# A change to a kernel

A Trainium2 kernel in Tile for eight cores. Each change is traced through the code before it is run; then its result is given, and at the end why.

## The inputs

From the reference program:

~~~python
D_MODEL = 1024
BATCH = 1
SEQ = 2048
DEPTH = 2
N_A_LAYERS = DEPTH // 2
N_B_LAYERS = DEPTH - N_A_LAYERS
GLA_HEADS = 4
GLA_KEY_DIM = D_MODEL // 2
GLA_VAL_DIM = D_MODEL
GLA_HEAD_K = GLA_KEY_DIM // GLA_HEADS
GLA_HEAD_V = GLA_VAL_DIM // GLA_HEADS
GLA_GATE_RANK = 16
GLA_GATE_NORMALIZER = 16.0
GLA_CHUNK = 64
GLA_SPLITS = [GLA_KEY_DIM, 2 * GLA_KEY_DIM, 2 * GLA_KEY_DIM + GLA_VAL_DIM, 2 * GLA_KEY_DIM + 2 * GLA_VAL_DIM]
GLA_IN_DIM = 2 * GLA_KEY_DIM + 2 * GLA_VAL_DIM + GLA_GATE_RANK
SB_HEADS = 16
SB_HEAD_DIM = D_MODEL // SB_HEADS
SB_WIDTH = SB_HEADS * SB_HEAD_DIM
SB_QBLOCK = 128
RMS_EPS = 1e-6
kernel_name = 'yoco_gla_stickbreaking_adaln'
_first_inputs = setup_float32
_narrow_inputs = setup_float32
~~~

The reference program's inputs, by name, type and shape, before any split over the cores:

~~~text
x: bfloat16 [1, 2048, 1024]
c: bfloat16 [1, 1024]
norm_gain: bfloat16 [2, 1024]
w_ada: bfloat16 [2, 1024, 3072]
b_ada: bfloat16 [2, 3072]
gla_w_in: bfloat16 [1, 1024, 3088]
gla_w_gk2: bfloat16 [1, 16, 512]
gla_b_gk: bfloat16 [1, 512]
gla_o_gain: bfloat16 [1, 256]
gla_w_out: bfloat16 [1, 1024, 1024]
kv_gain: bfloat16 [1024]
kv_w_ada: bfloat16 [1024, 2048]
kv_b_ada: bfloat16 [2048]
w_kv: bfloat16 [1024, 2048]
sb_w_in: bfloat16 [1, 1024, 2048]
sb_w_out: bfloat16 [1, 1024, 1024]
final_gain: bfloat16 [1024]
~~~

## The kernel

This version passes the check below.

~~~python
from concourse import mybir
import concourse.bass as bass
F = mybir.ActivationFunctionType
fp32 = mybir.dt.float32
bf = mybir.dt.bfloat16
ALU = mybir.AluOpType
G = [list(range(8))]
EPS = 1e-6
NEG = -30000.0
ALL = ("core_a", "core_b", "hbm")
SYNC = mybir.DependencyInfo(mybir.DependencyClass.Sync, mybir.DependencyReason.DATA)
NOSYNC = mybir.DependencyInfo(mybir.DependencyClass.NoSync, mybir.DependencyReason.DATA)
def input_shard_spec():
    return {
        "x": (None, ALL, None),
        "w_ada": (None, None, ALL),
        "b_ada": (None, ALL),
        "kv_w_ada": (None, ALL),
        "kv_b_ada": (ALL,),
    }
class Queue:
    def __init__(self, tc, eng):
        self.tc, self.eng, self.last = tc, eng, None
    def link(self, ins):
        if self.last is not None:
            self.tc.add_manual_dep(ins, self.last.name, NOSYNC, reason="engine order")
        self.last = ins
    def __getattr__(self, name):
        f = getattr(self.eng, name)
        def call(*a, **k):
            r = f(*a, **k)
            self.link(r.ins)
            return r
        return call
def kernel(tc, ins, outs):
    nc = tc.nc
    out = outs[0]
    pid = nc.sync.partition_id()
    x1_dram = nc.dram_tensor("x1_all", [2048, 1024], bf)
    V, A, PE, L = Queue(tc, nc.vector), Queue(tc, nc.scalar), Queue(tc, nc.tensor), Queue(tc, nc.gpsimd)
    mm = PE.matmul
    cm = []
    def enter(c):
        cm.append(c)
        return c.__enter__()
    P = enter(tc.sbuf_pool(name="persist", bufs=1))
    PA = enter(tc.psum_pool(name="psa", bufs=2))
    PB = enter(tc.psum_pool(name="psb", bufs=3))
    PO = enter(tc.psum_pool(name="pso", bufs=1))
    def psa(shape, dt=fp32):
        return PA.tile(shape, dt, tag="a", name="a")
    def psb(shape, dt=fp32):
        return PB.tile(shape, dt, tag="b", name="b")
    class Exchange:
        def __init__(self, shared, sems):
            self.c = tc.collective(replica_groups=G, shared_outs=shared, sems=sems)
            self.cc = self.c.__enter__()
            for i in self.cc.barrier_signals:
                L.link(i)
            self.sent = []
        def send(self, dst, src, sem=0, **k):
            self.sent.append((self.cc.sems[sem], self.cc.remote_dma_broadcast_einops(dst, src, remote_sem=self.cc.sems[sem], **k), dst))
            L.link(self.cc.last_trigger.ins)
            return self
        def close(self):
            for s, inc, dst in self.sent:
                self.cc.wait_inc(s, inc, acquire=[dst])
            self.c.__exit__(None, None, None)
            return self.cc
    def after(dma, cc):
        tc.add_manual_dep(dma.ins, cc.last_trigger.ins.name, SYNC, reason="load behind exchange")
    mhalf = P.tile([128, 1], fp32, name="mhalf")
    V.memset(mhalf[:], -0.5)
    def rstd_of(dst, acc, n):
        V.tensor_scalar(out=dst, in0=acc, scalar1=1.0 / n, scalar2=EPS, op0=ALU.mult, op1=ALU.add)
        L.tensor_tensor(out=dst, in0=dst, in1=mhalf[:].to_broadcast([128, dst.shape[-1]]), op=ALU.pow)
    wkvqg = {n: P.tile([128, 8, 128], bf, name=f"w_{n}") for n in "kvqg"}
    ws = {n: P.tile([128, 8, 128], bf, name=f"ws_{n}") for n in "kqgv"}
    wo2 = P.tile([128, 8, 1024], bf, name="wo2")
    fgain = {2: P.tile([128, 512], bf, name="fgain2"), 4: P.tile([128, 256], bf, name="fgain4")}
    gbc1 = P.tile([128, 1024], bf, name="gbc1")
    mods = P.tile([128, 64], fp32, name="mods")
    x1n = P.tile([128, 2, 1024], bf, name="x1n")
    bias = P.tile([128, 4], fp32, name="bias")
    bv = P.tile([1, 128], bf, name="bv")
    ones1 = P.tile([1, 128], bf, name="ones1")
    ident = P.tile([128, 128], bf, name="ident")
    negm = P.tile([128, 128], bf, name="negm")
    pair = {2: P.tile([128, 128], fp32, name="pair2"), 4: P.tile([128, 128], fp32, name="pair4")}
    with tc.sbuf_pool(name="s1", bufs=1) as S:
        pka = S.tile([34, 128], bf, name="pka")
        pkb = S.tile([12, 128], bf, name="pkb")
        wa = [S.tile([128, 8, 384], bf, name="wa0", tag="W1"), S.tile([128, 8, 384], bf, name="wa1", tag="W1"),
              S.tile([128, 8, 256], bf, name="wa2")]
        xt = S.tile([128, 2, 1024], bf, name="xt")
        q2 = nc.scalar
        q2.dma_start(out=pka[26:34, :], in_=ins["c"].rearrange("b (k p) -> (b k) p", p=128))
        q2.dma_start(out=pka[0:16, :], in_=ins["norm_gain"].rearrange("l (k p) -> (l k) p", p=128))
        nc.sync.dma_start(out=wa[0][:], in_=ins["w_ada"][0].rearrange("(k p) n -> p k n", p=128))
        q2.dma_start(out=pka[20:26, :], in_=ins["b_ada"].rearrange("l (k p) -> (l k) p", p=128))
        q2.dma_start(out=pka[16:20, :], in_=ins["gla_b_gk"].rearrange("l (k p) -> (l k) p", p=128))
        nc.sync.dma_start(out=xt[:], in_=ins["x"][0].rearrange("(j p) d -> p j d", p=128))
        win = ins["gla_w_in"][0].rearrange("(k p) n -> p k n", p=128)
        wgk = S.tile([128, 8, 16], bf, name="wgk")
        nc.sync.dma_start(out=wgk[:], in_=win[:, :, 3072:3088])
        wgk2 = S.tile([16, 512], bf, name="wgk2")
        nc.sync.dma_start(out=wgk2[:], in_=ins["gla_w_gk2"][0])
        wik = S.tile([128, 8, 512], bf, name="wik")
        nc.sync.dma_start(out=wik[:], in_=win[:, :, 512:1024])
        q2.dma_start(out=pkb[0:8, :], in_=ins["kv_gain"].rearrange("(k p) -> k p", p=128))
        q2.dma_start(out=pkb[8:10, :], in_=ins["gla_o_gain"].rearrange("l (k p) -> (l k) p", p=128))
        q2.dma_start(out=pkb[10:12, :], in_=ins["kv_b_ada"].rearrange("(k p) -> k p", p=128))
        sc = S.tile([128, 8], bf, name="sc")
        A.activation(out=sc[:, 0:1], in_=mhalf[:], func=F.Silu)
        wz = S.tile([128, 512], bf, name="wz")
        V.memset(wz[:], 0.0)
        V.memset(ones1[:], 1.0)
        L.memset(ident[:], 0.0)
        L.affine_select(out=ident[:], in_=ident[:], pattern=[[-1, 128]], compare_op=ALU.not_equal,
                        fill=1.0, base=0, channel_multiplier=1)
        rmask = S.tile([128, 16, 64], fp32, name="rmask", tag="F3")
        L.memset(rmask[:], 1.0)
        L.memset(rmask[:, :, 0:1], 0.0)
        rmask2 = S.tile([128, 4, 4], fp32, name="rmask2")
        L.memset(rmask2[:], 1.0)
        L.memset(rmask2[:, :, 0:1], 0.0)
        snd = S.tile([128, 8, 130], bf, name="snd")
        V.memset(snd[:], 0.0)
        pf = S.tile([128, 8, 128], fp32, name="pf")
        V.memset(pf[:, 0, :], 0.0)
        def warm(n):
            wp_ = psa([128, 1024])
            for i in range(n):
                mm(wp_[:, 0:512], wz[:, 0:128], wz[:], start=True, stop=True)
        warm(8)
        adag = S.tile([128, 8, 3], fp32, name="adag0")
        ex = Exchange([adag[:]], 1)
        acc0 = S.tile([128, 2], fp32, name="acc0")
        sqx = S.tile([128, 2, 1024], bf, name="sqx", tag="B1")
        rs0 = S.tile([128, 2], fp32, name="rs0")
        xn = S.tile([128, 2, 1024], bf, name="xn", tag="B2")
        V.scalar_tensor_tensor(out=sqx[:, 1, :], in0=xt[:, 1, :], scalar=1.0, in1=xt[:, 1, :], op0=ALU.mult, op1=ALU.mult,
                               accum_out=acc0[:, 1:2])
        A.activation(out=sqx[:, 0, :], in_=xt[:, 0, :], func=F.Square, accum_out=acc0[:, 0:1])
        pkaT = psb([128, 34], bf)
        PE.transpose(pkaT[:], pka[:], ident[0:34, 0:34])
        pkf = P.tile([128, 34], fp32, name="pkf")
        V.tensor_copy(out=pkf[:], in_=pkaT[:])
        A.activation(out=sc[:], in_=pkf[:, 26:34], func=F.Silu)
        rstd_of(rs0[:], acc0[:], 1024.0)
        def ada(adal, js, parts):
            adap = psb([128, len(js)])
            for i, j in enumerate(js):
                w, jj = (wa[0], j) if j < 3 else (wa[1], j - 3) if j < 6 else (wa[2], j - 6)
                for k in range(8):
                    mm(adap[:, i:i + 1], w[:, k, 128 * jj:128 * jj + 128], sc[:, k:k + 1], start=(k == 0), stop=(k == 7))
            i = 0
            for b in parts:
                n = b.shape[-1]
                V.tensor_tensor(out=adal[:, i:i + n], in0=adap[:, i:i + n], in1=b, op=ALU.add)
                i += n
        adal0 = S.tile([128, 3], fp32, name="adal0")
        ada(adal0, [0, 1, 2], [pkf[:, 20:23]])
        ex.send(adag[:], adal0[:], repeat="R p f -> S p R f")
        cc = ex.close()
        rcv = S.tile([128, 8, 130], bf, name="rcv")
        ex = Exchange([rcv[:]], 1)
        wiv = P.tile([128, 8, 1024], bf, name="wiv", tag="X0")
        after(nc.sync.dma_start(out=wiv[:], in_=win[:, :, 1024:2048]), cc)
        wiq = S.tile([128, 8, 512], bf, name="wiq")
        after(nc.sync.dma_start(out=wiq[:], in_=win[:, :, 0:512]), cc)
        wig = P.tile([128, 8, 1024], bf, name="wig", tag="X1")
        after(nc.sync.dma_start(out=wig[:], in_=win[:, :, 2048:3072]), cc)
        xTp = [psb([128, 4, 256], bf), psb([128, 4, 256], bf)]
        for j in range(2):
            V.tensor_scalar_mul(xn[:, j, :], xt[:, j, :], rs0[:, j:j + 1])
            for k in range(8):
                PE.transpose(xTp[k // 4][:, k % 4, 128 * j:128 * j + 128], xn[:, j, 128 * k:128 * k + 128], ident[:])
        warm(3)
        pkbT = psb([128, 12], bf)
        PE.transpose(pkbT[:], pkb[:], ident[0:12, 0:12])
        V.tensor_copy(out=mods[:, 0:24].rearrange("p (r j) -> p r j", j=3), in_=adag[:])
        a0 = S.tile([128, 8], fp32, name="a0")
        V.scalar_tensor_tensor(out=a0[:], in0=mods[:, 8:16], scalar=1.0, in1=pkf[:, 0:8], op0=ALU.add, op1=ALU.mult)
        hT = S.tile([128, 8, 256], bf, name="hT")
        for k in range(4):
            V.tensor_scalar(out=hT[:, k, :], in0=xTp[0][:, k, :], scalar1=a0[:, k:k + 1], scalar2=mods[:, k:k + 1],
                            op0=ALU.mult, op1=ALU.add)
            A.activation(out=hT[:, k + 4, :], in_=xTp[1][:, k, :], func=F.Identity, scale=a0[:, k + 4:k + 5], bias=mods[:, k + 4:k + 5])
        pkg = P.tile([128, 12], fp32, name="pkg")
        V.tensor_copy(out=pkg[:], in_=pkbT[:])
        nbgk = S.tile([128, 4], fp32, name="nbgk")
        V.tensor_scalar_mul(nbgk[:], pkf[:, 16:20], -1.0)
        gmask = S.tile([128, 2, 64], bf, name="gmask")
        L.memset(gmask[:], 1.0)
        gm2 = gmask[:].rearrange("p a b -> p (a b)")
        L.affine_select(out=gm2, in_=gm2, pattern=[[1, 128]], compare_op=ALU.is_ge, fill=0.0, base=0, channel_multiplier=-1)
        scm = S.tile([128, 8, 128], bf, name="scm")
        L.memset(scm[64:128, :, 0:64], 0.0)
        identf = S.tile([128, 128], fp32, name="identf")
        L.tensor_copy(out=identf[:], in_=ident[:])
        L.memset(negm[:], NEG)
        L.affine_select(out=negm[:], in_=negm[:], pattern=[[-1, 128]], compare_op=ALU.is_ge, fill=0.0, base=0, channel_multiplier=1)
        for n in (2, 4):
            L.memset(pair[n][:], 0.0)
            for base in range(128 // n - 128, 128, 128 // n):
                L.affine_select(out=pair[n][:], in_=pair[n][:], pattern=[[-1, 128]], compare_op=ALU.not_equal,
                                fill=1.0 / 1024, base=base, channel_multiplier=1)
        fl = lambda t: t[:].rearrange("p a b -> p (a b)")
        fl4 = lambda t: t[:].rearrange("p a b c -> p (a b c)")
        lr = psb([16, 256])
        for k in range(8):
            mm(lr[:], wgk[:, k, :], hT[:, k, :], start=(k == 0), stop=(k == 7))
        lrs = S.tile([16, 256], bf, name="lrs")
        V.tensor_copy(out=lrs[:], in_=lr[:])
        kp = psa([128, 4, 256])
        gkp = psa([128, 4, 256])
        for h in range(4):
            for k in range(8):
                mm(kp[:, h, :], wik[:, k, 128 * h:128 * h + 128], hT[:, k, :], start=(k == 0), stop=(k == 7))
            if h == 0:
                for hh in range(4):
                    mm(gkp[:, hh, :], wgk2[:, 128 * hh:128 * hh + 128], lrs[:], start=True, stop=True)
        spg = S.tile([128, 4, 256], fp32, name="spg", tag="F1")
        for h in range(4):
            A.activation(out=spg[:, h, :], in_=gkp[:, h, :], func=F.Softplus, scale=-1.0, bias=nbgk[:, h:h + 1])
        tick = S.tile([128, 1], fp32, name="tick")
        A.activation(out=tick[:], in_=spg[:, 3, 255:256], func=F.Exp, scale=-1.0)
        bs = S.tile([128, 16, 64], fp32, name="bs")
        V.tensor_tensor_scan(out=fl(bs), data0=fl(rmask), data1=fl(spg), initial=0.0, op0=ALU.mult, op1=ALU.add)
        bl = S.tile([128, 4, 4], fp32, name="bl")
        V.tensor_copy(out=fl(bl), in_=bs[:, :, 63])
        df = S.tile([128, 16, 64], fp32, name="df", tag="F2")
        V.tensor_tensor(out=df[:], in0=fl(bl).unsqueeze(2).to_broadcast([128, 16, 64]), in1=bs[:], op=ALU.subtract)
        ci = S.tile([128, 4, 4], fp32, name="ci")
        V.tensor_tensor_scan(out=fl(ci), data0=fl(rmask2), data1=fl(bl), initial=0.0, op0=ALU.mult, op1=ALU.add)
        ekt = S.tile([128, 4, 4, 64], bf, name="ekt", tag="K2")
        ek = S.tile([128, 4, 4, 64], bf, name="ek")
        eq = S.tile([128, 4, 256], bf, name="eq")
        dec = S.tile([128, 4, 4], fp32, name="dec")
        decP = S.tile([128, 4, 2], fp32, name="decP")
        ec = S.tile([128, 4, 4], fp32, name="ec")
        kT = S.tile([128, 4, 4, 64], bf, name="kT", tag="K1")
        A.copy(fl4(kT), fl(kp))
        A.activation(out=fl4(ekt), in_=fl(df), func=F.Exp, scale=-1.0 / 16)
        A.activation(out=fl(dec), in_=fl(bl), func=F.Exp, scale=-1.0 / 16)
        A.activation(out=fl(ec), in_=fl(ci), func=F.Exp, scale=-1.0 / 16)
        dec2 = dec[:].rearrange("p h (t c) -> p h t c", c=2)
        kmix = S.tile([128, 8, 2, 64], bf, name="kmix")
        kte = S.tile([128, 8, 2, 64], bf, name="kte", tag="K3")
        kT2 = kT[:].rearrange("p h (t c) i -> p (h t) c i", c=2)
        ekt2 = ekt[:].rearrange("p h (t c) i -> p (h t) c i", c=2)
        V.tensor_tensor(out=kmix[:, :, 0, :], in0=kT2[:, :, 0, :], in1=ekt2[:, :, 0, :], op=ALU.mult)
        V.tensor_tensor(out=kte[:, :, 1, :], in0=kT2[:, :, 1, :], in1=ekt2[:, :, 1, :], op=ALU.mult)
        V.tensor_tensor(out=kte[:, :, 0, :], in0=kmix[:, :, 0, :],
                        in1=dec2[:, :, :, 1].rearrange("p h t -> p (h t)").unsqueeze(2).to_broadcast([128, 8, 64]), op=ALU.mult)
        V.tensor_tensor(out=decP[:], in0=dec2[:, :, :, 0], in1=dec2[:, :, :, 1], op=ALU.mult)
        V.tensor_copy(out=snd[:, :, 128].rearrange("p (h e) -> p h e", e=2), in_=ec[:, :, 3:4].to_broadcast([128, 4, 2]))
        v = S.tile([128, 2, 1024], bf, name="v")
        ktn = S.tile([128, 8, 128], bf, name="ktn")
        sl = S.tile([128, 4, 256], bf, name="sl")
        def tok_proj(dst, w, tt, n):
            for k in range(8):
                mm(dst, hT[:, k, 128 * tt:128 * tt + 128], w[:, k, 512 * n:512 * n + 512], start=(k == 0), stop=(k == 7))
        def state(tt):
            ip = psa([128, 4, 256])
            for h in range(4):
                mm(ip[:, h, :], ktn[:, 2 * h + tt, :], v[:, tt, 256 * h:256 * h + 256], start=True, stop=True)
            return ip
        vp = psa([128, 1024])
        tok_proj(vp[:, 0:512], wiv, 0, 0)
        tok_proj(vp[:, 512:1024], wiv, 0, 1)
        A.copy(v[:, 0, :], vp[:])
        vp = [psb([128, 512]), psb([128, 512])]
        tok_proj(vp[0][:], wiv, 1, 0)
        A.copy(v[:, 1, 0:512], vp[0][:])
        ktp = psb([128, 8, 128], bf)
        for i in range(8):
            PE.transpose(ktp[:, i, :], kte[:, i, :, :].rearrange("p a b -> p (a b)"), ident[:])
        V.tensor_copy(out=ktn[:], in_=ktp[:])
        tok_proj(vp[1][:], wiv, 1, 1)
        ip = state(0)
        A.copy(fl(sl), fl(ip))
        V.tensor_copy(out=v[:, 1, 512:1024], in_=vp[1][:])
        ip = state(1)
        for h in range(4):
            V.scalar_tensor_tensor(out=snd[:, 2 * h:2 * h + 2, 0:128], in0=sl[:, h, :].rearrange("p (a b) -> p a b", a=2),
                                   scalar=decP[:, h, 1:2], in1=ip[:, h, :].rearrange("p (a b) -> p a b", a=2),
                                   op0=ALU.mult, op1=ALU.add)
        ex.send(rcv[:], snd[:], rearrange="R p S f -> S p R f")
        cc = ex.close()
        sin = S.tile([128, 8, 128], bf, name="sin")
        ex = Exchange([sin[:]], 1)
        after(nc.sync.dma_start(out=wa[1][:], in_=ins["w_ada"][1].rearrange("(k p) n -> p k n", p=128)), cc)
        after(nc.sync.dma_start(out=wa[2][:], in_=ins["kv_w_ada"].rearrange("(k p) n -> p k n", p=128)), cc)
        A.activation(out=fl4(ek), in_=fl(bs), func=F.Exp, scale=1.0 / 16)
        A.activation(out=fl(eq), in_=fl(bs), func=F.Exp, scale=-1.0 / 16)
        ek2 = ek[:].rearrange("p h (t c) i -> p (h t) c i", c=2)
        ke0 = S.tile([128, 8, 64], bf, name="ke0")
        V.tensor_tensor(out=kmix[:, :, 1, :], in0=kT2[:, :, 1, :], in1=ek2[:, :, 1, :], op=ALU.mult)
        V.tensor_tensor(out=ke0[:], in0=kT2[:, :, 0, :], in1=ek2[:, :, 0, :], op=ALU.mult)
        qp = psa([128, 4, 256])
        for h in range(4):
            for k in range(8):
                mm(qp[:, h, :], wiq[:, k, 128 * h:128 * h + 128], hT[:, k, :], start=(k == 0), stop=(k == 7))
        qT = S.tile([128, 4, 256], bf, name="qT")
        gcol0 = S.tile([128, 8, 128], fp32, name="gcol0", tag="F2")
        A.copy(gcol0[:], mods[:, 16:24].unsqueeze(2).to_broadcast([128, 8, 128]))
        A.mul(fl(qT), fl(qp), 128.0 ** -0.5)
        decf = S.tile([128, 8], fp32, name="decf")
        V.tensor_copy(out=decf[:], in_=rcv[:, :, 128])
        for r in range(7):
            V.scalar_tensor_tensor(out=pf[:, r + 1, :], in0=pf[:, r, :], scalar=decf[:, r:r + 1], in1=rcv[:, r, 0:128],
                                   op0=ALU.mult, op1=ALU.add)
        ret = S.tile([128, 8, 128], bf, name="ret", tag="K2")
        V.tensor_copy(out=ret[:], in_=pf[:])
        ex.send(sin[:], ret[:], rearrange="R p S f -> S p R f")
        cc = ex.close()
        adag1 = S.tile([128, 8, 5], fp32, name="adag1")
        ex = Exchange([adag1[:]], 1)
        wout = S.tile([128, 8, 1024], bf, name="wout")
        wo_ = ins["gla_w_out"][0].rearrange("(k p) n -> p k n", p=128)
        for n in range(2):
            after(nc.sync.dma_start(out=wout[:, :, 512 * n:512 * n + 512], in_=wo_[:, :, 512 * n:512 * n + 512]), cc)
        qe = S.tile([128, 8, 2, 64], bf, name="qe")
        V.tensor_tensor(out=fl4(qe), in0=fl(qT), in1=fl(eq), op=ALU.mult)
        qb = S.tile([128, 8, 2, 64], bf, name="qb")
        V.tensor_copy(out=qb[:, :, 0, :], in_=qe[:, :, 0, :])
        V.tensor_tensor(out=qb[:, :, 1, :], in0=qe[:, :, 1, :],
                        in1=dec2[:, :, :, 0].rearrange("p h t -> p (h t)").unsqueeze(2).to_broadcast([128, 8, 64]), op=ALU.mult)
        qs = S.tile([128, 4, 128], bf, name="qs")
        V.tensor_tensor(out=qs[:], in0=qb[:].rearrange("p (h t) c i -> p h t (c i)", t=2)[:, :, 1, :],
                        in1=decP[:, :, 0:1].to_broadcast([128, 4, 128]), op=ALU.mult)
        sg = S.tile([128, 2, 1024], bf, name="sg")
        def gproj(tt):
            gp = psa([128, 1024])
            tok_proj(gp[:, 0:512], wig, tt, 0)
            tok_proj(gp[:, 512:1024], wig, tt, 1)
            A.activation(out=sg[:, tt, :], in_=gp[:], func=F.Silu)
        def columns(dst, gcol):
            gbp = psa([128, 8, 128])
            for k in range(8):
                mm(gbp[:, k, :], gcol[:, k, :], identf[:], start=True, stop=True)
            A.copy(dst[:], fl(gbp))
        gproj(0)
        gbc0 = S.tile([128, 1024], bf, name="gbc0")
        columns(gbc0, gcol0)
        scp = psa([128, 8, 2, 64])
        for i in range(8):
            mm(scp[0:64, i, 0, :], ke0[:, i, :], qe[:, i, 0, :], start=True, stop=True)
            mm(scp[:, i, 1, :], kmix[:, i, :, :].rearrange("p a b -> p (a b)"), qe[:, i, 1, :], start=True, stop=True)
        scm4 = scm[:].rearrange("p a (c i) -> p a c i", c=2)
        V.tensor_tensor(out=scm4[0:64, :, 0, :], in0=scp[0:64, :, 0, :],
                        in1=gmask[0:64, 0, :].unsqueeze(1).to_broadcast([64, 8, 64]), op=ALU.mult)
        V.tensor_tensor(out=scm4[:, :, 1, :], in0=scp[:, :, 1, :],
                        in1=gmask[:, 1, :].unsqueeze(1).to_broadcast([128, 8, 64]), op=ALU.mult)
        adal1 = S.tile([128, 5], fp32, name="adal1")
        ada(adal1, [3, 4, 5, 6, 7], [pkf[:, 23:26], pkg[:, 10:12]])
        ex.send(adag1[:], adal1[:], repeat="R p f -> S p R f")
        cc = ex.close()
        wkv = ins["w_kv"].rearrange("(k p) n -> p k n", p=128)
        wsb = ins["sb_w_in"][0].rearrange("(k p) n -> p k n", p=128)
        after(nc.sync.dma_start(out=wkvqg["k"][:], in_=wkv[:, :, bass.ds(pid * 128, 128)]), cc)
        after(nc.sync.dma_start(out=wkvqg["q"][:], in_=wsb[:, :, bass.ds(pid * 128, 128)]), cc)
        after(nc.sync.dma_start(out=wkvqg["v"][:], in_=wkv[:, :, bass.ds(pid * 128 + 1024, 128)]), cc)
        after(nc.sync.dma_start(out=wkvqg["g"][:], in_=wsb[:, :, bass.ds(pid * 128 + 1024, 128)]), cc)
        after(nc.sync.dma_start(out=wo2[:], in_=ins["sb_w_out"][0].rearrange("(k p) n -> p k n", p=128)), cc)
        fg = ins["final_gain"]
        for n in (2, 4):
            R, cw = 128 // n, 1024 // n
            for j in range(n):
                after(nc.sync.dma_start(out=fgain[n][R * j:R * j + R, :], in_=fg[cw * j:cw * j + cw].partition_broadcast(R)), cc)
        sqo = S.tile([128, 2, 1024], bf, name="sqo", tag="B1")
        acco = S.tile([128, 8], fp32, name="acco")
        rso = S.tile([128, 8], fp32, name="rso")
        yn = S.tile([128, 2, 1024], bf, name="yn", tag="B2")
        yT = S.tile([128, 8, 256], bf, name="yT")
        acc1 = S.tile([128, 2, 2], fp32, name="acc1")
        rs1 = S.tile([128, 2], fp32, name="rs1")
        op = {}
        def o_tile(tt):
            op[tt] = psa([128, 1024])
            for h in range(4):
                hs = slice(256 * h, 256 * h + 256)
                sh = sin[:, 2 * h:2 * h + 2, :].rearrange("p a b -> p (a b)")
                mm(op[tt][:, hs], scm[:, 2 * h + tt, :], v[:, tt, hs], start=True, stop=False)
                qbt = qb[:, 2 * h + tt, :, :].rearrange("p a b -> p (a b)")
                if tt:
                    mm(op[tt][:, hs], qbt, sl[:, h, :], start=False, stop=False)
                    mm(op[tt][:, hs], qs[:, h, :], sh, start=False, stop=True)
                else:
                    mm(op[tt][:, hs], qbt, sh, start=False, stop=True)
            for h in range(4):
                hs = slice(256 * h, 256 * h + 256)
                A.activation(out=sqo[:, tt, hs], in_=op[tt][:, hs], func=F.Square, accum_out=acco[:, 4 * tt + h:4 * tt + h + 1])
            a4 = slice(4 * tt, 4 * tt + 4)
            rstd_of(rso[:, a4], acco[:, a4], 256.0)
        def o_norm(tt):
            for h in range(4):
                hs = slice(256 * h, 256 * h + 256)
                V.scalar_tensor_tensor(out=yn[:, tt, hs], in0=op[tt][:, hs], scalar=rso[:, 4 * tt + h:4 * tt + h + 1],
                                       in1=sg[:, tt, hs], op0=ALU.mult, op1=ALU.mult)
        def y_tile(tt):
            ts = slice(128 * tt, 128 * tt + 128)
            for e in range(2):
                yp = psb([128, 4, 128], bf)
                for h in range(4):
                    PE.transpose(yp[:, h, :], yn[:, tt, 256 * h + 128 * e:256 * h + 128 * e + 128], ident[:])
                dst = yT[:].rearrange("p (h e) t -> p h e t", e=2)[:, :, e, ts]
                if e:
                    V.tensor_scalar_mul(dst, yp[:], pkg[:, 9:10])
                else:
                    A.mul(dst, yp[:], pkg[:, 8:9])
        xg = [P.tile([128, 8, 8, 128], bf, name=f"xg{p}", tag=f"X{p}") for p in range(2)]
        xnn = S.tile([128, 2, 1024], bf, name="xnn", tag="B2")
        mix = S.tile([128, 2, 1024], bf, name="mix", tag="F1")
        xn2 = [P.tile([128, 8, 128], bf, name=f"xn2_{p}") for p in range(2)]
        wps = {}
        def w_out(tt, n):
            wps[tt, n] = psb([128, 512])
            for k in range(8):
                mm(wps[tt, n][:], yT[:, k, 128 * tt:128 * tt + 128], wout[:, k, 512 * n:512 * n + 512], start=(k == 0), stop=(k == 7))
        def x1_half(tt, n):
            ns = slice(512 * n, 512 * n + 512)
            V.tensor_tensor(out=mix[:, tt, ns], in0=wps[tt, n][:], in1=gbc0[:, ns], op=ALU.mult)
            V.tensor_tensor(out=x1n[:, tt, ns], in0=mix[:, tt, ns], in1=xt[:, tt, ns], op=ALU.add)
            A.activation(out=sqo[:, tt, ns], in_=x1n[:, tt, ns], func=F.Square, accum_out=acc1[:, tt, n:n + 1])
        def x1_norm(tt):
            V.tensor_tensor(out=rs1[:, tt:tt + 1], in0=acc1[:, tt, 0:1], in1=acc1[:, tt, 1:2], op=ALU.add)
            rstd_of(rs1[:, tt:tt + 1], rs1[:, tt:tt + 1], 1024.0)
            V.tensor_scalar_mul(xnn[:, tt, :], x1n[:, tt, :], rs1[:, tt:tt + 1])
            for e in range(2):
                tp = psb([128, 4, 128], bf)
                for k in range(4):
                    PE.transpose(tp[:, k, :], xnn[:, tt, 512 * e + 128 * k:512 * e + 128 * k + 128], ident[:])
                if e:
                    A.copy(xn2[tt][:, 4:8, :], tp[:])
                else:
                    V.tensor_copy(out=xn2[tt][:, 0:4, :], in_=tp[:])
        akv = S.tile([128, 8], fp32, name="akv")
        aq = S.tile([128, 8], fp32, name="aq")
        shb = S.tile([128, 2, 8], bf, name="shb")
        ex = Exchange([t[:] for t in xg] + [x1_dram[:, :]], 3)
        o_tile(0)
        gproj(1)
        o_norm(0)
        o_tile(1)
        y_tile(0)
        w_out(0, 0)
        o_norm(1)
        x1_half(0, 0)
        w_out(0, 1)
        y_tile(1)
        x1_half(0, 1)
        w_out(1, 0)
        x1_norm(0)
        ex.send(xg[0][:], xn2[0][:], sem=0, repeat="R p k t -> S p R k t")
        x1_half(1, 0)
        w_out(1, 1)
        V.tensor_copy(out=mods[:, 24:48].rearrange("p (r j) -> p r j", j=3), in_=adag1[:, :, 0:3])
        V.tensor_copy(out=mods[:, 48:64].rearrange("p (r j) -> p r j", j=2), in_=adag1[:, :, 3:5])
        V.scalar_tensor_tensor(out=akv[:], in0=mods[:, 56:64], scalar=1.0, in1=pkg[:, 0:8], op0=ALU.add, op1=ALU.mult)
        V.scalar_tensor_tensor(out=aq[:], in0=mods[:, 32:40], scalar=1.0, in1=pkf[:, 8:16], op0=ALU.add, op1=ALU.mult)
        V.tensor_copy(out=shb[:, 0, :], in_=mods[:, 48:56])
        V.tensor_copy(out=shb[:, 1, :], in_=mods[:, 24:32])
        gcol1 = S.tile([128, 8, 128], fp32, name="gcol1", tag="F2")
        A.copy(gcol1[:], mods[:, 40:48].unsqueeze(2).to_broadcast([128, 8, 128]))
        x1_half(1, 1)
        columns(gbc1, gcol1)
        x1_norm(1)
        ex.send(xg[1][:], xn2[1][:], sem=1, repeat="R p k t -> S p R k t")
        ex.send(x1_dram[:, :], x1n[:], sem=2, repeat="R p j d -> S (R j p) d")
        cc = ex.close()
        for k in range(8):
            V.tensor_scalar_mul(ws["k"][:, k, :], wkvqg["k"][:, k, :], akv[:, k:k + 1])
            A.mul(ws["q"][:, k, :], wkvqg["q"][:, k, :], aq[:, k:k + 1])
        L.tensor_tensor(out=ws["g"][:], in0=wkvqg["g"][:], in1=aq[:].unsqueeze(2).to_broadcast([128, 8, 128]), op=ALU.mult)
        for k in range(8):
            V.tensor_scalar_mul(ws["v"][:, k, :], wkvqg["v"][:, k, :], akv[:, k:k + 1])
        bp = psb([128, 4])
        for i, n in enumerate("kqg"):
            for k in range(8):
                mm(bp[:, i:i + 1], wkvqg[n][:, k, :], shb[:, 0 if n == "k" else 1, k:k + 1], start=(k == 0), stop=(k == 7))
        V.tensor_copy(out=bias[:, 0:3], in_=bp[:, 0:3])
        V.tensor_scalar_mul(bias[:, 1:2], bias[:, 1:2], 0.125)
        bvp = psb([1, 128])
        for k in range(8):
            mm(bvp[:], shb[:, 0, k:k + 1], wkvqg["v"][:, k, :], start=(k == 0), stop=(k == 7))
        V.tensor_copy(out=bv[:], in_=bvp[:])
    for k in range(8):
        (V if k < 5 else L).tensor_tensor(out=wo2[:, k, :], in0=wo2[:, k, :], in1=gbc1[:], op=ALU.mult)
    LEAD = 3
    LAG = 3
    with tc.sbuf_pool(name="s2", bufs=1) as S2, tc.sbuf_pool(name="ap", bufs=LEAD + 3) as AP_, tc.sbuf_pool(name="wp", bufs=4) as WP, \
            tc.sbuf_pool(name="fin", bufs=2) as FN:
        zero = S2.tile([128, 1024], fp32, name="zero")
        V.memset(zero[:], 0.0)
        qT1 = S2.tile([128, 8, 2, 128], bf, name="qT1")
        kT1 = S2.tile([128, 8, 2, 128], bf, name="kT1")
        gT1 = S2.tile([128, 8, 2, 128], bf, name="gT1")
        v1 = S2.tile([128, 8, 2, 128], bf, name="v1")
        qf = qT1[:].rearrange("p a b c -> p (a b c)")
        kf = kT1[:].rearrange("p a b c -> p (a b c)")
        gf = gT1[:].rearrange("p a b c -> p (a b c)")
        now = [0]
        late = []
        def defer(f):
            late.append((now[0], f))
        def flush(age):
            while late and late[0][0] <= now[0] - age:
                late.pop(0)[1]()
        pend = []
        def unit(p, rq, names):
            rs = slice(4 * rq, 4 * rq + 4)
            for n in names:
                pr = psb([128, 4, 128])
                if n == "v":
                    for r in range(4):
                        for k in range(8):
                            mm(pr[:, r, :], xg[p][:, 4 * rq + r, k, :], ws["v"][:, k, :], start=(k == 0), stop=False)
                        mm(pr[:, r, :], ones1[:], bv[:], start=False, stop=True)
                        yield
                else:
                    for k in range(8):
                        mm(pr[:], ws[n][:, k, :], xg[p][:, rs, k, :], start=(k == 0), stop=(k == 7))
                        if k % 2:
                            yield
                pend.append((n, p, rs, pr))
        def whole(p, rq, names):
            for n in names:
                list(unit(p, rq, n))
                evac()
        def evac():
            while pend:
                n, p, rs, pr = pend.pop(0)
                if n == "v":
                    A.copy(v1[:, rs, p, :], pr[:])
                elif n == "k":
                    A.activation(out=kT1[:, rs, p, :], in_=pr[:], func=F.Identity, bias=bias[:, 0:1])
                elif n == "q":
                    A.activation(out=qT1[:, rs, p, :], in_=pr[:], func=F.Identity, scale=0.125, bias=bias[:, 1:2])
                else:
                    sgm = FN.tile([128, 4, 128], bf, tag="sgm", name="sgm")
                    gpre = FN.tile([128, 4, 128], bf, tag="gpre", name="gpre")
                    A.activation(out=sgm[:], in_=pr[:], func=F.Sigmoid, bias=bias[:, 2:3])
                    A.activation(out=gpre[:], in_=pr[:], func=F.Identity, bias=bias[:, 2:3])
                    defer(lambda o=gT1[:, rs, p, :], a=gpre, b=sgm: V.tensor_tensor(out=o, in0=a[:], in1=b[:], op=ALU.mult))
        def cuts(T):
            W = 128 * (T + 1)
            e = [W, 0] if T < 8 else [W, 512, 0] if T < 12 else [W, 1024, 0] if T < 15 else [W, 1024, 512, 0]
            return [(T, b, a) for a, b in zip(e, e[1:])]
        steps = [cuts(0) + cuts(1) + cuts(2)] + [[c] for T in range(3, 16) for c in cuts(T)]
        NS = len(steps)
        where = {}
        for s, st in enumerate(steps):
            o = 0
            for j, c in enumerate(st):
                where[c] = (s, o + j, o)
                o += c[2] - c[1]
        groups = [range(0, 4), range(4, 8), range(8, 12), range(12, 14), range(14, 16)]
        of = {T: g for g, ts in enumerate(groups) for T in ts}
        last = [max(s for s, st in enumerate(steps) if st[-1][0] in ts) for ts in groups]
        a_t, w_t, wT_t, og_t, ov_t, orc_t, rows_t, x1r_t, yg_t, edge = {}, {}, {}, {}, {}, {}, {}, {}, {}, {}
        def segs(c):
            T, s0, s1 = c
            return [(c, a, min(a + 512, s1)) for a in range(s0, s1, 512)][::-1]
        def z_seg(c, b0, b1):
            T, s0, s1 = c
            s, ao, _ = where[c]
            W, w = 128 * (T + 1), b1 - b0
            z = psa([128, 2, 512])
            for h in range(2):
                mm(z[:, h, 0:w], qf[64 * h:64 * h + 64, 128 * T:128 * T + 128], kf[64 * h:64 * h + 64, b0:b1],
                   start=True, stop=(b1 < W))
            if b1 == W:
                for h in range(2):
                    mm(z[:, h, w - 128:w], negm[:], ident[:], start=False, stop=True)
            A.activation(out=a_t[s][:, :, ao + b0 - s0:ao + b1 - s0], in_=z[:, :, 0:w], func=F.Sigmoid, scale=-1.0)
        def x_seg(c, b0, b1):
            s, _, wo = where[c]
            nb, c0 = (b1 - b0) // 128, (b0 - c[1] + wo) // 128
            tp = psb([128, nb, 2, 128], bf)
            for b in range(nb):
                for h in range(2):
                    PE.transpose(tp[:, b, h, :], w_t[s][:, h, 128 * (c0 + b):128 * (c0 + b) + 128], ident[:])
            A.copy(wT_t[s][:, c0:c0 + nb, :, :], tp[:])
        def scan(c):
            T, s0, s1 = c
            s, ao, wo = where[c]
            n, a, wt = s1 - s0, a_t[s], w_t[s]
            top = s1 == 128 * (T + 1)
            if not top:
                L.tensor_copy(out=a[:, :, ao + n:ao + n + 1], in_=edge[T])
            for h in range(2):
                ah = a[:, h, ao:ao + n]
                V.tensor_tensor_scan(out=ah[:, ::-1], data0=ah[:, ::-1], data1=zero[:, 0:n],
                                     initial=1.0 if top else edge[T][:, h, :], op0=ALU.mult, op1=ALU.add)
                L.tensor_tensor(out=wt[:, h, wo:wo + n], in0=a[:, h, ao + 1:ao + n + 1], in1=ah, op=ALU.subtract)
            edge[T] = a[:, :, ao:ao + 1]
        def pv(c):
            T, s0, s1 = c
            s, _, wo = where[c]
            if s1 == 128 * (T + 1):
                ov_t[T] = PO.tile([128, 128], fp32, tag="o", name="o")
            ov = ov_t[T]
            for b in range(s1 // 128 - 1, s0 // 128 - 1, -1):
                for h in range(2):
                    mm(ov[64 * h:64 * h + 64, :], v1[:, b // 2, b % 2, 64 * h:64 * h + 64], wT_t[s][:, b + (wo - s0) // 128, h, :],
                       start=(b == T), stop=(b == 0), skip_group_check=True)
            if s0 == 0:
                ovs = FN.tile([128, 128], bf, tag="ovs", name="ovs", bufs=4)
                A.copy(ovs[:], ov[:])
                defer(lambda: gate(T, ovs))
        def rows_of(g):
            R = 16 * len(groups[g])
            return R, 128 // R, 8 * R
        def gate(T, ovs):
            g = of[T]
            if T == groups[g][0]:
                og_t[g] = FN.tile([128, 8, rows_of(g)[0]], bf, tag="og", name="og")
            o = 128 * (T - groups[g][0])
            V.tensor_tensor(out=og_t[g][:].rearrange("p a b -> p (a b)")[:, o:o + 128], in0=ovs[:],
                            in1=gf[:, 128 * T:128 * T + 128], op=ALU.mult)
        ex_t = {}
        def open_a2a(g):
            R = rows_of(g)[0]
            x1r_t[g] = FN.tile([R, 1024], bf, tag="x1r", name="x1r")
            nc.sync.dma_start(out=x1r_t[g][:], in_=x1_dram[bass.ds(pid * R + 128 * groups[g][0], R), :])
            orc_t[g] = FN.tile([128, 8, R], bf, tag="orc", name="orc")
            ex_t["e"] = Exchange([orc_t[g][:]], 1)
        def send_a2a(g):
            ex_t["e"].send(orc_t[g][:], og_t[g][:], rearrange="R p S f -> S p R f")
            ex_t["e"].close()
        def rows1(g):
            R, n, cw = rows_of(g)
            fo = psb([128, cw])
            for k in range(9):
                for j in range(n):
                    fh, hs = fo[R * j:R * j + R, :], slice(cw * j, cw * j + cw)
                    tp = dict(tile_position=(0, R * j)) if R == 32 else {}
                    if k:
                        mm(fh, orc_t[g][:, k - 1, :], wo2[:, k - 1, hs], start=False, stop=(k == 8), skip_group_check=True, **tp)
                    else:
                        mm(fh, ident[0:R, 0:R], x1r_t[g][:, hs], start=True, stop=False, skip_group_check=True, **tp)
            x2 = FN.tile([128, cw], fp32, tag="x2", name="x2")
            sqf = FN.tile([128, cw], bf, tag="sqf", name="sqf")
            acc = FN.tile([128, 1], fp32, tag="acc", name="acc")
            A.activation(out=sqf[:], in_=fo[:], func=F.Square, accum_out=acc[:])
            A.copy(x2[:], fo[:])
            tot = psb([128, 1])
            mm(tot[:], pair[n][:], acc[:], start=True, stop=True)
            rows_t[g] = (x2, tot)
        def rows2(g):
            rf = FN.tile([128, 1], fp32, tag="rf", name="rf")
            V.tensor_scalar_add(rf[:], rows_t[g][1][:], EPS)
            L.tensor_tensor(out=rf[:], in0=rf[:], in1=mhalf[:], op=ALU.pow)
            rows_t[g] = (rows_t[g][0], rf)
        def open_y(*gs):
            for i, g in enumerate(gs):
                yg_t[g] = P.tile([128, 8, rows_of(g)[2]], bf, tag=f"X{i}", name="yg")
            ex_t["e"] = Exchange([yg_t[g][:] for g in gs], len(gs))
        def rows3(g):
            R, n, cw = rows_of(g)
            y = FN.tile([128, cw], bf, tag="y", name="y")
            x2, rf = rows_t[g]
            V.scalar_tensor_tensor(out=y[:], in0=x2[:], scalar=rf[:], in1=fgain[n][:], op0=ALU.mult, op1=ALU.mult)
            rows_t[g] = y
        def send_y(g, sem=0):
            ex_t["e"].send(yg_t[g][:], rows_t[g][:], sem=sem, repeat="R p f -> S p R f")
        def store(*gs):
            ex_t["e"].close()
            for g in gs:
                R, n, cw = rows_of(g)
                for j in range(n):
                    t0 = 128 * groups[g][0]
                    nc.sync.dma_start(out=out[0, t0:t0 + 8 * R, cw * j:cw * j + cw].rearrange("(r p) d -> p r d", p=R),
                                      in_=yg_t[g][R * j:R * j + R, :, :])
        def start(s):
            a_t[s] = AP_.tile([128, 2, 1027], fp32, tag="a", name="a")
            for c in steps[s]:
                if c[2] == 128 * (c[0] + 1):
                    e = where[c][1] + c[2] - c[1]
                    V.memset(a_t[s][:, :, e:e + 1], 1.0)
            return [g for c in steps[s] for g in segs(c)]
        units = {0: [(0, 1, "k")], 1: [(0, 1, "q"), (1, 0, "g")], 2: [(1, 1, "k")], 3: [(1, 1, "q")], 4: [(0, 1, "v")],
                 5: [(1, 1, "v")], 6: [(0, 1, "g")], 7: [(1, 1, "g")]}
        todo = {}
        def at(s, f, *a):
            todo.setdefault(s, []).append(lambda: f(*a))
        for g in range(3):
            s = last[g] + LAG + 1
            at(s + 2, open_a2a, g)
            at(s + 3, send_a2a, g)
            r = s + (6, 6, 4)[g]
            at(r, rows1, g)
            at(r + 2 - g // 2, rows2, g)
            at(r + 2 - g // 2, open_y, g)
            at(r + 3 - g // 2, rows3, g)
            at(r + 4 - g // 2, send_y, g)
            at(r + 4 - g // 2, store, g)
        at(NS + LAG, open_a2a, 3)
        at(NS + LAG, send_a2a, 3)
        whole(0, 0, "kqvg")
        whole(1, 0, "kq")
        for s in range(LEAD):
            for z in start(s):
                z_seg(*z)
            if s == 0:
                whole(1, 0, "v")
        for s in range(NS + LAG + 1):
            now[0] = s
            zs = start(s + LEAD) if s + LEAD < NS else []
            xs = []
            if 0 <= s - LAG < NS:
                wT_t[s - LAG] = WP.tile([128, 8, 2, 128], bf, tag="wT", name="wT", bufs=3)
                xs = [g for c in steps[s - LAG] for g in segs(c)]
            us = [x for u in units.get(s, ()) for x in [unit(*u)]]
            un = (None for u in us for _ in u)
            for j in range(max(len(zs), len(xs), 1)):
                if j < len(zs):
                    z_seg(*zs[j])
                evac()
                next(un, None)
                if j < len(xs):
                    x_seg(*xs[j])
                next(un, None)
            if s < NS:
                w_t[s] = WP.tile([128, 2, 1024], bf, tag="w", name="w")
                for c in steps[s]:
                    scan(c)
            flush(2 if s < NS else 1)
            if 0 <= s - LAG - 1:
                for c in steps[s - LAG - 1]:
                    pv(c)
            for f in todo.pop(s, ()):
                f()
            list(un)
        flush(0)
        for s in sorted(todo):
            for f in todo[s]:
                f()
        open_a2a(4)
        send_a2a(4)
        rows1(3)
        rows2(3)
        rows3(3)
        open_y(3, 4)
        send_y(3)
        rows1(4)
        rows2(4)
        rows3(4)
        send_y(4, 1)
        store(3, 4)
    for c in reversed(cm):
        c.__exit__(None, None, None)
~~~

## The check

Each version is built for the chip and then run in the instruction-level simulator with its race detector on. The run must end, and the outputs must be finite and agree with the reference within bounds. A version can fail by a data race, a semaphore race, a deadlock, NaN or inf, wrong values, a read of memory that it has not written, or a refusal by the build. The simulator fills memory that was never written with NaN and refuses most reads of bytes that still belong to an earlier tile. Tile gives a tile its slot at its first write; tiles of one tag take their slots in the order in which the code first writes them, while other ready work may be reordered; a deadlock over slots is found when the kernel is built. The race detector takes semaphore waits and drains, with what follows from them, as order. Queue order serves between TensorE's matmuls and transposes, except in the row-tile case below; on another engine it does not order a compute instruction's write after an earlier compute instruction's read, whatever the distance. It also counts as data races, when nothing orders them, two engines on one PSUM bank and 32-partition quadrant, reads included; two matmuls from different row tiles of one tiling mode into one bank and quadrant; and two Pool instructions in which different Q7 cores both read or both write the same 16 partitions, the cores being counted from each operand's start partition. A wait on an engine's compute instruction covers its earlier compute instructions. Most reads of SBUF or PSUM bytes last written under another tensor's name are refused, padding included.

## Change 1, to the kernel above

~~~diff
--- before.py
+++ after.py
@@ -490,7 +490,7 @@
     for k in range(8):
         (V if k < 5 else L).tensor_tensor(out=wo2[:, k, :], in0=wo2[:, k, :], in1=gbc1[:], op=ALU.mult)
     LEAD = 3
-    LAG = 3
+    LAG = 2
     with tc.sbuf_pool(name="s2", bufs=1) as S2, tc.sbuf_pool(name="ap", bufs=LEAD + 3) as AP_, tc.sbuf_pool(name="wp", bufs=4) as WP, \
             tc.sbuf_pool(name="fin", bufs=2) as FN:
         zero = S2.tile([128, 1024], fp32, name="zero")
@@ -510,14 +510,14 @@
             while late and late[0][0] <= now[0] - age:
                 late.pop(0)[1]()
         pend = []
-        def unit(p, rq, names):
-            rs = slice(4 * rq, 4 * rq + 4)
+        def unit(p, r0, r1, names):
+            rs, nr = slice(r0, r1), r1 - r0
             for n in names:
-                pr = psb([128, 4, 128])
+                pr = psb([128, nr, 128])
                 if n == "v":
-                    for r in range(4):
+                    for r in range(nr):
                         for k in range(8):
-                            mm(pr[:, r, :], xg[p][:, 4 * rq + r, k, :], ws["v"][:, k, :], start=(k == 0), stop=False)
+                            mm(pr[:, r, :], xg[p][:, r0 + r, k, :], ws["v"][:, k, :], start=(k == 0), stop=False)
                         mm(pr[:, r, :], ones1[:], bv[:], start=False, stop=True)
                         yield
                 else:
@@ -526,9 +526,9 @@
                         if k % 2:
                             yield
                 pend.append((n, p, rs, pr))
-        def whole(p, rq, names):
+        def whole(p, r0, r1, names):
             for n in names:
-                list(unit(p, rq, n))
+                list(unit(p, r0, r1, n))
                 evac()
         def evac():
             while pend:
@@ -540,8 +540,8 @@
                 elif n == "q":
                     A.activation(out=qT1[:, rs, p, :], in_=pr[:], func=F.Identity, scale=0.125, bias=bias[:, 1:2])
                 else:
-                    sgm = FN.tile([128, 4, 128], bf, tag="sgm", name="sgm")
-                    gpre = FN.tile([128, 4, 128], bf, tag="gpre", name="gpre")
+                    sgm = FN.tile([128, rs.stop - rs.start, 128], bf, tag="sgm", name="sgm")
+                    gpre = FN.tile([128, rs.stop - rs.start, 128], bf, tag="gpre", name="gpre")
                     A.activation(out=sgm[:], in_=pr[:], func=F.Sigmoid, bias=bias[:, 2:3])
                     A.activation(out=gpre[:], in_=pr[:], func=F.Identity, bias=bias[:, 2:3])
                     defer(lambda o=gT1[:, rs, p, :], a=gpre, b=sgm: V.tensor_tensor(out=o, in0=a[:], in1=b[:], op=ALU.mult))
@@ -595,7 +595,8 @@
                 ah = a[:, h, ao:ao + n]
                 V.tensor_tensor_scan(out=ah[:, ::-1], data0=ah[:, ::-1], data1=zero[:, 0:n],
                                      initial=1.0 if top else edge[T][:, h, :], op0=ALU.mult, op1=ALU.add)
-                L.tensor_tensor(out=wt[:, h, wo:wo + n], in0=a[:, h, ao + 1:ao + n + 1], in1=ah, op=ALU.subtract)
+                e = V if h and s >= NS - 3 else L
+                e.tensor_tensor(out=wt[:, h, wo:wo + n], in0=a[:, h, ao + 1:ao + n + 1], in1=ah, op=ALU.subtract)
             edge[T] = a[:, :, ao:ao + 1]
         def pv(c):
             T, s0, s1 = c
@@ -657,7 +658,8 @@
             rows_t[g] = (rows_t[g][0], rf)
         def open_y(*gs):
             for i, g in enumerate(gs):
-                yg_t[g] = P.tile([128, 8, rows_of(g)[2]], bf, tag=f"X{i}", name="yg")
+                pool, tag = (P, f"X{i}") if len(gs) > 1 else (S2, "yg")
+                yg_t[g] = pool.tile([128, 8, rows_of(g)[2]], bf, tag=tag, name="yg")
             ex_t["e"] = Exchange([yg_t[g][:] for g in gs], len(gs))
         def rows3(g):
             R, n, cw = rows_of(g)
@@ -682,31 +684,33 @@
                     e = where[c][1] + c[2] - c[1]
                     V.memset(a_t[s][:, :, e:e + 1], 1.0)
             return [g for c in steps[s] for g in segs(c)]
-        units = {0: [(0, 1, "k")], 1: [(0, 1, "q"), (1, 0, "g")], 2: [(1, 1, "k")], 3: [(1, 1, "q")], 4: [(0, 1, "v")],
-                 5: [(1, 1, "v")], 6: [(0, 1, "g")], 7: [(1, 1, "g")]}
+        units = {0: [(0, 4, 6, "kq")], 1: [(0, 0, 4, "g")], 2: [(1, 0, 4, "g")], 3: [(1, 4, 6, "k")], 4: [(1, 4, 6, "q")],
+                 5: [(0, 4, 6, "v")], 6: [(1, 4, 6, "v")], 7: [(0, 4, 6, "g")], 8: [(1, 4, 6, "g")], 9: [(0, 6, 8, "k")],
+                 10: [(0, 6, 8, "q")], 11: [(1, 6, 8, "k")], 12: [(1, 6, 8, "q")], 13: [(0, 6, 8, "v")], 14: [(1, 6, 8, "v")],
+                 15: [(0, 6, 8, "g")], 16: [(1, 6, 8, "g")]}
         todo = {}
         def at(s, f, *a):
             todo.setdefault(s, []).append(lambda: f(*a))
         for g in range(3):
             s = last[g] + LAG + 1
             at(s + 2, open_a2a, g)
-            at(s + 3, send_a2a, g)
-            r = s + (6, 6, 4)[g]
+            at(s + 2, send_a2a, g)
+            r = (10, 13, 20)[g]
             at(r, rows1, g)
-            at(r + 2 - g // 2, rows2, g)
-            at(r + 2 - g // 2, open_y, g)
-            at(r + 3 - g // 2, rows3, g)
-            at(r + 4 - g // 2, send_y, g)
-            at(r + 4 - g // 2, store, g)
-        at(NS + LAG, open_a2a, 3)
-        at(NS + LAG, send_a2a, 3)
-        whole(0, 0, "kqvg")
-        whole(1, 0, "kq")
+            at(r + 1, rows2, g)
+            at(r + 1, open_y, g)
+            at(r + 2, rows3, g)
+            at(r + 3 - g // 2, send_y, g)
+            at(r + 3 - g // 2, store, g)
+        at(NS, open_a2a, 3)
+        at(NS, send_a2a, 3)
+        whole(0, 0, 4, "kqv")
+        whole(1, 0, 4, "kq")
         for s in range(LEAD):
             for z in start(s):
                 z_seg(*z)
             if s == 0:
-                whole(1, 0, "v")
+                whole(1, 0, 4, "v")
         for s in range(NS + LAG + 1):
             now[0] = s
             zs = start(s + LEAD) if s + LEAD < NS else []
~~~

### Trace

1. Hunks in order.
 - `LAG` goes 3→2. It sets the distances of `x_seg`, `pv` and the a2a todo entries of groups 0 to 2, and the life of the `w` slots.
 - `unit`/`whole` take `r0, r1`; the `pr` tile in psb tag "b" becomes `[128, nr, 128]`.
 - `sgm`/`gpre` take the width of `rs`.
 - `scan` sends the h=1 subtraction to V for `s >= NS - 3`.
 - `open_y` uses an `S2` tile with tag "yg" when it has one group.
 - The `units` table becomes 17 entries of 2 or 4 ranks.
 - Todo times for groups 0 to 2 change; group 3's exchange moves to NS.
 - The prologue omits "g".

2. Step numbers. `steps[0]` holds T=0,1,2. T=3..7 are steps 1..5. T=8..11 have two cuts each: T=8 is 6,7; T=9 is 8,9; T=10 is 10,11; T=11 is 12,13. T=12 is 14,15; T=13 is 16,17; T=14 is 18,19; T=15 is 20,21,22. So NS=23, and `last` is 1, 5, 13, 17, 22.

3. `LAG` and the slots. At iteration s, `x_seg` reads `w_t[s-2]`, the scan writes `w_t[s]`, and `pv` reads `wT_t[s-3]`. At most three `w` tiles are live against bufs=4. `wT` has tiles s-2 and s-3 live against bufs=3. The `a` ring has LEAD+3=6 slots; tile s+3 is written in iteration s, and its slot's previous holder, s-3, was last read by the scans of steps s-3 and s-2 (through `edge`). No circular wait appears.

4. `scan` on V. `e.tensor_tensor(out=wt[:, h, ...], in0=a[...], in1=ah)` takes SBUF operands that all start at partition 0, legal on either engine, and Tile inserts the semaphores. The two halves of `wt` are disjoint. The local `e` shadows nothing that is used later in `scan`.

5. `open_y` and space. A single group 0, 1 or 2 has R=64, so yg is 8×512×2 = 8192 bytes. A rough total: persist about 80 KB, S2 about 28 KB with yg, AP 24.6 KB, WP 28.7 KB, FN about 21 KB. That is near 183 KB against about 208 KB usable, so the growth fits. Moving yg out of tag X0 is also necessary, since `xg[0]` is still read by units as late as iteration 15, while `open_y(0)` runs at 11.

6. The todo order, by iteration.
 - Group 0: s=4; a2a at 6; rows1 10; rows2 and open_y 11; rows3 12; send_y and store 13. `pv` of T=3 is at 4, its gate is deferred at 4, and `flush(2)` runs it at 6 before the todo list.
 - Group 1: s=8; a2a at 10, after group 0's rows1; rows1 13; open_y 14; send and store 16. Group 0's store at 13 precedes open_y(1).
 - Group 2: s=16; a2a 18; rows1 20; open_y 21; rows3, send and store 22, rows3 being appended first.
 - Group 3: a2a at 23. `pv` of step 17 runs at 20 and its gate is flushed by 22.
 Only one exchange is open at any time, since each `close` comes before the next `Exchange`.

7. g and v. `gT1` for ranks 0–3 comes from units 1 and 2: evacuated at 2 and 3, multiplied through `late` in FIFO order ahead of the gates of T=0..2, which `pv` defers at 3 after that evac. v for T=8 (unit 5, evacuated at 6) is needed by `pv` at 9; v for ranks 6,7 (units 13,14) is needed at 17. Both are in time.

8. k and q: is each written before `z_seg` reads it? Block T is rank T//2, half T%2, and `z_seg` for step s+3 runs in iteration s. T=8 (step 6) is read at iteration 3; unit 0 `(0, 4, 6, "kq")` is appended by the end of 0 and evacuated in 1. That closes.

9. T=9 (step 8) is read at iteration 5. Its k is unit 3, finished at 3, evacuated in 4. Its q is unit 4: `4: [(1, 4, 6, "q")]`. Does that unit reach an `evac` before iteration 5's first `z_seg`? In iteration 4, `zs = start(7)` is the cut (8,0,512), one segment. `xs` is `steps[2]`, T=4 with W=640, two segments. The j loop therefore makes 2 trips, with 4 calls of `next(un, None)`.

10. The generator yields at `if k % 2: yield`, k=1,3,5,7: exactly four yields. The fourth `next` stops at the yield after k=7, short of `pend.append((n, p, rs, pr))`. The append happens only in `list(un)` at the iteration's end, and no `evac()` follows it there.

11. Iteration 5, j=0: the code is `z_seg(*zs[j])` and then `evac()`. `zs[0]` for the cut (9,512,1280) is the reversed list's first segment, (1024,1280). Its matmul takes `qf[64 * h:64 * h + 64, 128 * T:128 * T + 128]`, columns 1152:1280, which is `qT1[:, 4, 1, :]`. Writers of `qT1` traced before that point: ranks 0–3 for both halves in the prologue, ranks 4,5 for p=0 in iteration 1. None covers p=1 of rank 4. The Activation that writes it is traced after this read, so Tile sees a write after a read and orders the write second; no semaphore can reverse that.

12. Did the old table have this? It put `(1, 1, "q")` at 3, evacuated in 4, one iteration before the read at 5. The new table removed that slack.

13. The same pattern elsewhere. T=12 (step 14) is read at 11, its q is unit 10; iteration 10 has one z segment and two x segments, again four `next` calls, so the q is evacuated after the first `z_seg`. T=13 (step 16) is read at 13, its q is unit 12; iteration 12 has two and two, four calls, with the same result.

14. What the read meets: those bytes of `qT1` are either never written or last written under a name of pool "s1". Either way the run refuses them, or reads NaN fill. The tile itself has its slot from the prologue, so the build has nothing to stop on.

15. Weighing. Slots, space, exchange order, operands of the moved subtraction, g and v all hold. The read of `qT1` for T=9 before its evacuation is certain on every schedule, and it comes at iteration 5, ahead of its two repeats. The forecast is a refused read of unwritten bytes, with NaN as the less likely form.

Verdict before the run: it reads memory that it has not written, or goes out of bounds (chance of passing: 4 in 100).

### Result

The version read memory that it had not written, or went out of bounds.

~~~text
concourse.bass_interp.WorkerFailure: Worker process crashed during simulation: 1 (exit code 1), 2 (exit code 1), 3 (exit code 1), 4 (exit code 1), 5 (exit code 1), 6 (exit code 1), 7 (exit code 1), 8 (exit code 1)
Worker 1 raised RuntimeError: Attempt to read data for sbuf tensor qT1_941 (id: 112) accessed memory that's potentially conflicting with
- wa1_137 (line 93, id: 31)
(The other workers' errors are in this exception's `raised`, and on stderr.)
~~~

## Trying a fix

Steps 9 to 11 and 13: worker 1's read of qT1_941 (id 112) meets bytes last held by wa1_137 (line 93, id 31) because a unit finished by list(un) waits for the next iteration's evac(), behind z_seg. An evac() after list(un) mends all three places.

~~~diff
--- before.py
+++ after.py
@@ -740,4 +740,5 @@
                 f()
             list(un)
+            evac()
         flush(0)
         for s in sorted(todo):
~~~

Units 4, 10 and 12 are now evacuated in iterations 4, 10 and 12, before the reads at 5, 11 and 13. Unit 0 and the k and v units keep their margins. PSUM slots are released earlier; g products enter late no later, and at most two sgm and gpre pairs are live. No space is added. The remaining risk is a race among the moved exchanges that the refused read hid. Chance of passing: 87 in 100.

The patched version passed the check.

The run confirms that one `evac()` behind `list(un)` removes the refused read, and that the exchange race the forecast feared was not reported; the patched version was not run on a chip. The patch cures the fault and keeps the new table. It changes the Activation queue's order: it now evacuates late-finished units ahead of the next iteration's first sigmoid. By the same trace, an `evac()` ahead of `z_seg(*zs[j])` would serve too (not run).

## Why change 1 failed

Deciding rule: Tile tracks dependencies in traced order, so a write traced later can only be ordered after the read; the task's check refuses most reads of bytes last written under another name. In the kernel before the change `3: [(1, 1, "q")]` left one iteration for the evacuation.

A chip would be harmed too: the code orders the read first, so scores would use stale bytes (not run).

The trace in hindsight. The forecast before the first run was right. Steps 9 to 11 decided it.

Step 5 is false at "AP 24.6 KB". The `a` tile is `[128, 2, 1027], fp32`, 8216 bytes in six slots, 49,296 bytes. Its "near 183 KB" then becomes about 208,000 bytes against about 212,800. The fit is narrow, and the run settles it, since the build went through to simulation.

The result settles step 14's alternative: old bytes of `wa1`, not NaN fill. Step 13's repeats at T=12 and T=13 were never reached in the failing run; in the patched version both q units are evacuated before their reads, and the run passes.

To carry over. When a change re-times producer units in a software pipeline, check for each that its evacuation is traced before the first consumer: finished in an iteration whose `evac()` calls are over, it becomes readable only after the next iteration's first consumer.
